# A change to a kernel

A Trainium2 kernel in Tile. Each change is traced through the code before it is run; then its result is given, and at the end why.

## The inputs

From the reference program:

~~~python
D_MODEL = 1024
BATCH = 1
SEQ = 256
DEPTH = 2
DEC_BATCH = 8
DEC_SEQ = 4
PAST_LEN = 1024
PAGE_SIZE = 128
HEAD_DIM = 64
MIX_WIDTH = D_MODEL
SGU_WIDTH = MIX_WIDTH // 4
SGU_GROUPS = 4
SGU_GROUP_DIM = SGU_WIDTH // SGU_GROUPS
ATT_WIDTH = MIX_WIDTH - SGU_WIDTH
N_ATT_HEADS = ATT_WIDTH // HEAD_DIM
DIL_PATTERNS = ((128, 1), (512, 4), (2048, 16))
HEADS_PER_PATTERN = N_ATT_HEADS // len(DIL_PATTERNS)
ROT_DIM = HEAD_DIM // 4
ROPE_THETA = 500000.0
CHUNK = 128
QBLOCK = 128
N_MEM = 256
MEM_HEADS = 4
MEM_HEAD_DIM = D_MODEL // MEM_HEADS
D_FF = 4 * D_MODEL
IN_COLS = 3 * ATT_WIDTH + 2 * SGU_WIDTH
DEEPNORM_ALPHA = (2 * DEPTH) ** 0.25
DEEPNORM_BETA = (8 * DEPTH) ** -0.25
LN_EPS = 1e-5
NEG = -1e30
kernel_name = 'hymba_style_dilated_attn_chunk_sgu_deepnorm_step'
_first_inputs = setup_inputs
_narrow_inputs = setup_inputs
~~~

The reference program's inputs, by name, type and shape:

~~~text
x_prompt: float32 [1, 256, 1024]
x_sample: float32 [8, 4, 1024]
cache_kv_w128: float32 [2, 8, 128, 2, 4, 64]
cache_kv_w512: float32 [2, 8, 512, 2, 4, 64]
cache_kv_w2048: float32 [2, 8, 1024, 2, 4, 64]
cache_mem_kv: float32 [2, 8, 256, 2, 4, 256]
mem_prompt: float32 [1, 256, 1024]
w_in: float32 [2, 1024, 2816]
sgu_ln_g: float32 [2, 256]
sgu_ln_b: float32 [2, 256]
w_spatial: float32 [2, 4, 128, 128]
b_spatial: float32 [2, 4, 128]
w_mix_out: float32 [2, 1024, 1024]
ln1_g: float32 [2, 1024]
ln1_b: float32 [2, 1024]
w_xq: float32 [2, 1024, 1024]
w_xkv: float32 [2, 1024, 2048]
w_xo: float32 [2, 1024, 1024]
ln2_g: float32 [2, 1024]
ln2_b: float32 [2, 1024]
w_up: float32 [2, 1024, 4096]
w_down: float32 [2, 4096, 1024]
ln3_g: float32 [2, 1024]
ln3_b: float32 [2, 1024]
~~~

## The kernel

This version passes the check below. Parts that the changes do not touch are left out, as marked.

~~~python
from contextlib import ExitStack
import numpy as np
import concourse.bass as bass
import concourse.tile as tile
from concourse import mybir
from concourse.bass_utils import run_bass_kernel_spmd
F32 = mybir.dt.float32
F32R = mybir.dt.float32r
AF = mybir.ActivationFunctionType
ALU = mybir.AluOpType
AX = mybir.AxisListType
D = 1024
SEQ = 256
NB = 8
NT = 4
NS = NB * NT
TOK = SEQ + NS
DEPTH = 2
PAST = 1024
KT = 8
ATT = 768
ALPHA = (2 * DEPTH) ** 0.25
EPS = 1e-5
NEG = -1e30
EXP_LN = "natural_log_exp_and_others"
GELU_C = float(np.sqrt(2.0 / np.pi))
C_ID, C_ONE, C_MQ, C_MD, C_BD, C_RC, C_RS, C_RP, C_END = 0, 128, 256, 1024, 1440, 1472, 1760, 2048, 2080
def constants():
    c = np.zeros((128, C_END), np.float32)
    c[:, C_ID:C_ID + 128] = np.eye(128)
    c[:, C_ONE:C_ONE + 128] = 1.0 / D
    dist = 128 + np.arange(128)[:, None] - np.arange(256)[None, :]
    for g, (win, dil) in enumerate(((128, 1), (512, 4), (2048, 16))):
        ok = (dist >= 0) & (dist <= win) & (dist % dil == 0)
        c[:, C_MQ + 256 * g:C_MQ + 256 * (g + 1)] = np.where(ok, 0.0, NEG)
    r = np.arange(128)
    t, b = r // 32, (r % 32) // 4
    c[:, C_MD:C_MD + 128] = np.where(np.arange(128)[None, :] >= t[:, None], 0.0, NEG)
    n = np.arange(32)
    nb, nt = n // 4, n % 4
    same = nb[None, :] == b[:, None]
    for g in range(3):
        seen = nt[None, :] <= t[:, None] if g == 0 else nt[None, :] == t[:, None]
        c[:, C_MD + 320 + 32 * g:C_MD + 352 + 32 * g] = np.where(same & seen, 0.0, NEG)
    c[:32, C_BD:C_BD + 32] = nb[:, None] == nb[None, :]
    pos = np.concatenate([np.arange(SEQ), PAST + np.tile(np.arange(NT), NB)]).astype(np.float32)
    inv = (500000.0 ** (-np.arange(8) / 8.0)).astype(np.float32)
    ang = (pos[:, None] * inv[None, :]).astype(np.float32).astype(np.float64)
    cos, sin = np.cos(ang).T, np.sin(ang).T
    c[:, C_RC:C_RC + TOK] = 1.0
    for h in (0, 64):
        c[h:h + 8, C_RC:C_RC + TOK] = cos
        c[h + 8:h + 16, C_RC:C_RC + TOK] = cos
        c[h:h + 8, C_RS:C_RS + TOK] = -sin
        c[h + 8:h + 16, C_RS:C_RS + TOK] = sin
    c[:, C_RP:C_RP + 32] = np.arange(128)[:, None] == nt[None, :]
    return c
class Null:
    def __getattr__(self, name):
        return self
    def __call__(self, *a, **k):
        return self
    def __getitem__(self, i):
        return self
    def __enter__(self):
        return self
    def __exit__(self, *a):
        return False
class Stream:
    def __init__(self, pool, nc, tag, shape, bufs, order, source, recording):
        self.pool, self.nc, self.tag, self.shape, self.bufs = pool, nc, tag, shape, bufs
        self.order, self.source, self.recording = order, source, recording
        self.issued, self.pos, self.tiles = 0, 0, {}
    def issue(self, n=1):
        if self.recording:
            return
        while n and self.issued < min(len(self.order), max(self.pos - 1, 0) + self.bufs):
            t = self.pool.tile(self.shape, F32, name=self.tag, tag=self.tag, bufs=self.bufs)
# ... lines 79 to 83 left out
    def request(self, key, ahead):
        i = self.pos
        self.pos += 1
        if self.recording:
            self.order.append(key)
            return self.pool.tile(self.shape, F32)
# ... lines 90 to 92 left out
class Tasks:
    def __init__(self):
        self.now = 0.0
        self.flags = {}
        self.bg = []
    def flag(self, name, latency=1200.0):
        self.flags[name] = self.now + latency
    def add(self, gen, prio=5, wait=None, delay=0.0):
        self.bg.append([prio, wait if wait else self.now + delay, gen])
        self.bg.sort(key=lambda e: e[0])
    def ready(self, e):
        return self.flags.get(e[1], 1e18) if isinstance(e[1], str) else e[1]
    def step(self, stall=False):
        todo = [e for e in self.bg if self.ready(e) <= self.now]
        if not todo:
            if not stall or not self.bg:
                return None
            todo = [min(self.bg, key=self.ready)]
            assert self.ready(todo[0]) < 1e17, "all tasks wait"
            self.now = self.ready(todo[0])
        e = todo[0]
# ... lines 114 to 123 left out
        return r[0]
    def run(self, main, rate, until=None):
        credit = 0.0
        for cost in main:
            credit = min(credit + cost * rate, 4000.0)
            while credit > 0:
                r = self.step()
                if r is None:
                    break
                credit -= r
            if until is not None and until in self.flags:
                break
    def drain(self):
        while self.bg:
            self.step(True)
def build(ctx, tc, I, O, worder, corder, recording):
    nc = tc.nc
    V, S, G, T = nc.vector, nc.scalar, nc.gpsimd, nc.tensor
    sb = ctx.enter_context(tc.tile_pool(name="sb", bufs=1))
    pp = ctx.enter_context(tc.tile_pool(name="pp", bufs=1, space=bass.MemoryType.PSUM))
    def slot(shape, dt=F32, name="slot"):
        return sb.tile(shape, dt, name=name, tag="slot", bufs=8)
    def etile(name="e", w=TOK):
        return sb.tile([128, w], F32, name=name, tag="e", bufs=6)
    def ptile(w, name="p3"):
        return sb.tile([128, w], F32, name=name, tag="p3", bufs=3)
    def small(w, name="sm"):
        return sb.tile([128, w], F32, name=name, tag="small", bufs=12)
    def lnt(name):
        return sb.tile([128, TOK], F32, name=name, tag="ln" + name)
    def stg(name="stg"):
        return sb.tile([128, 512], F32, name=name, tag="stg", bufs=2)
    def acc(name="acc"):
        return pp.tile([128, 512], F32, name=name, tag="acc", bufs=3)
    def tr(name="tr"):
        return pp.tile([128, 512], F32, name=name, tag="tr", bufs=3)
    def dec(name="dec"):
        return pp.tile([128, 512], F32, name=name, tag="dec", bufs=2)
    def wsrc(t, key):
        name, l, k0, c0 = key
        return [(t, I[name][l, k0:k0 + 1024, c0:c0 + 256].rearrange("(k p) n -> p k n", p=128))]
    def csrc(t, key):
        name, l, i, kv = key
        if name == "mem":
# ... lines 168 to 170 left out
        dst = t.rearrange("p (t c) -> p t c", t=4)
# ... lines 172 to 185 left out
        pos = 0
        done = 0
        parts = {}
    W = Weights()
    W.parts = {}
    def split_to(j):
        while W.done <= min(j, 2 * len(worder) - 1):
            k = W.done
            if k % 2 == 0:
                W.raw = ws.request(worder[k // 2], 1)
                cs.issue(1)
            raw = W.raw[:, :, 128 * (k % 2):128 * (k % 2) + 128]
            h = sb.tile([128, KT, 128], F32R, name="wh", tag="wh", bufs=3)
            lo = sb.tile([128, KT, 128], F32R, name="wl", tag="wl", bufs=3)
            S.activation(h, raw, AF.Copy)
            V.tensor_sub(lo, raw, h.bitcast(F32))
            W.parts[k] = (h, lo)
            W.done += 1
    def weights(n, key, look):
        i = W.pos
        W.pos += n
        if recording:
            for j in range(i, i + n):
                if j % 2 == 0:
                    worder.append(key)
            return [(nc, nc)] * n
        split_to(i + look)
        return [W.parts.pop(j) for j in range(i, i + n)]
    def mm3(ps, wt, H, L, k, first, last):
        wh, wl = wt
        T.matmul(ps, wh[:, k], H[:, k], start=first, stop=False)
        T.matmul(ps, wh[:, k], L[:, k], start=False, stop=False)
        T.matmul(ps, wl[:, k], H[:, k], start=False, stop=last)
    def linear(name, l, k0, tiles, H, L, N, evac, first_group=False):
        n = 0
        for i, c in enumerate(tiles):
            key = (name, l, k0, 256 * c)
            if i == 0 and first_group:
                pair = weights(2, key, 2)
                ps = [acc(), acc()]
                for k in range(KT):
                    for a in range(2):
                        mm3(ps[a][:, :N], pair[a], H, L, k, k == 0, k == KT - 1)
                tasks.now += 48 * (N * 0.4167 + 3)
                for a in range(2):
                    evac(2 * c + a, ps[a][:, :N])
                yield 48 * (N * 0.4167 + 3)
                continue
            for a in range(2):
                (wt,) = weights(1, key, 2)
                ps = acc()
                for k in range(KT):
                    mm3(ps[:, :N], wt, H, L, k, k == 0, k == KT - 1)
                tasks.now += 24 * (N * 0.4167 + 3)
                evac(2 * c + a, ps[:, :N])
                yield 24 * (N * 0.4167 + 3)
    const = sb.tile([128, C_END], F32, name="const")
    nc.sync.dma_start(out=const[:, 0:C_MQ], in_=I["const"][:, 0:C_MQ])
    ident = const[:, C_ID:C_ID + 128]
    ones = const[:, C_ONE:C_ONE + 128]
    mq = const[:, C_MQ:C_MQ + 768].rearrange("p (g k) -> p g k", g=3)
    md = const[:, C_MD:C_MD + 416]
# ... lines 248 to 258 left out
    lnr = sb.tile([96, 128], F32, name="lnr")
# ... lines 260 to 264 left out
    zq = sb.tile([128, 2304], F32, name="zq")
    zp = [sb.tile([128, 1184], F32, name=f"zp{i}") for i in range(2)]
    z2 = sb.tile([128, 640], F32, name="z2")
    zn = sb.tile([128, 2, 128], F32, name="zn")
# ... lines 269 to 272 left out
    V.memset(zn, 0.0)
    def diag(z, base, outer, n_outer, inner, n_inner, last=1):
        v = z[:, base:base + outer * n_outer] if base + outer * n_outer <= z.shape[1] else None
        assert v is not None
# ... lines 277 to 280 left out
    xres = sb.tile([128, KT, TOK], F32, name="xres")
    xH = slot([128, KT, TOK], F32R, name="xH")
    xL = slot([128, KT, TOK], F32R, name="xL")
    for n in range(KT):
        ps = tr()
# ... lines 286 to 290 left out
    tasks = Tasks()
    S.preload_act_table_set(EXP_LN)
    lnp = sb.tile([128, 96], F32, name="lnp")
    def norm_parameters():
        p0 = tr()
        T.transpose(p0[:, 0:96], lnr[0:96, :], ident[0:96, 0:96])
        S.copy(lnp, p0[:, 0:96])
        yield 110, 0
    def lncol(j, a, l, n):
        c = 32 * j + 16 * a + 8 * l + n
        return lnp[:, c:c + 1]
    def scaled_input():
        for n in range(KT):
            G.tensor_add(xres[:, n], xH[:, n].bitcast(F32), xL[:, n].bitcast(F32))
            G.tensor_scalar(xres[:, n], xres[:, n], ALPHA, None, op0=ALU.mult)
            yield 0, 2000
    tasks.add(scaled_input(), 6, delay=10000)
    tasks.add(norm_parameters(), 6, delay=30000)
    class LN:
        def __init__(self):
            self.s, self.q, self.c = lnt("s"), lnt("q"), lnt("c")
            self.done, self.centered = [], False
            self.sums = []
        def sums_of(self, n):
            e = etile("sq")
            S.activation(e, xres[:, n], AF.Square)
            if n == 7:
                self.e7 = e
                return
            self.sums.append((xres[:, n], e))
            if len(self.sums) == 2:
                (x0, e0), (x1, e1) = self.sums
                G.tensor_add(self.s, x0, x1)
                G.tensor_add(self.q, e0, e1)
            elif len(self.sums) > 2:
                G.tensor_add(self.s, self.s, xres[:, n])
                G.tensor_add(self.q, self.q, e)
        def add(self, n, ps):
            V.tensor_add(xres[:, n], xres[:, n], ps)
            if self.centered:
                self.shift()
                self.sums_of(n)
            else:
                self.done.append(n)
            if n == 1:
                G.tensor_add(self.s, xres[:, 0], xres[:, 1])
                tasks.add(self.center(), 0, delay=1500)
# ... lines 338 to 348 left out
        def shift(self):
            if self.next < KT:
                k = self.next
                G.tensor_sub(xres[:, k], xres[:, k], self.c)
                self.next += 1
        def finish(self, j, l, H, L, last=None, flag=None):
            pd, pq = tr(), tr()
            T.matmul(pd[:, :TOK], ones, self.s, start=True, stop=False)
            T.matmul(pq[:, :TOK], ones, self.q, start=True, stop=False)
            T.matmul(pd[:, :TOK], ones, xres[:, 7], start=False, stop=True)
            T.matmul(pq[:, :TOK], ones, self.e7, start=False, stop=True)
            self.pd, self.pq = pd[:, :TOK], pq[:, :TOK]
            yield from self.apply(j, l, H, L, last)
            if flag:
                tasks.flag(flag, 0.0)
        def apply(self, j, l, H, L, last=None):
            yield 2000, 0
            m2, rstd = self.c, self.q
            S.activation(m2, self.pd, AF.Square)
            S.activation(self.s, self.pd, AF.Copy)
            V.scalar_tensor_tensor(out=m2, in0=self.pq, scalar=EPS, in1=m2, op0=ALU.add, op1=ALU.subtract)
            S.activation(m2, m2, AF.Ln)
            S.activation(rstd, m2, AF.Exp, scale=-0.5)
            yield 0, 2500
            y = {}
            for i in range(KT + 2):
                if i < KT:
                    y[i] = etile("y")
                    if i in (0, 1, 4):
                        V.tensor_sub(y[i], xres[:, i], self.pd)
                    else:
                        G.tensor_sub(y[i], xres[:, i], self.s)
                n = i - 1
                if 0 <= n < KT:
                    V.scalar_tensor_tensor(out=y[n], in0=y[n], scalar=lncol(j, 0, l, n), in1=rstd,
                                           op0=ALU.mult, op1=ALU.mult)
                    dst = H if last is None else last
                    S.activation(dst[:, n], y[n], AF.Identity, bias=lncol(j, 1, l, n))
                n = i - 2
                if n >= 0 and last is None:
                    V.scalar_tensor_tensor(out=L[:, n], in0=y[n], scalar=lncol(j, 1, l, n),
                                           in1=H[:, n].bitcast(F32), op0=ALU.add, op1=ALU.subtract)
                    G.tensor_scalar(xres[:, n], y.pop(n), lncol(j, 1, l, n), ALPHA, op0=ALU.add, op1=ALU.mult)
                yield 0, 900
    def gelu2(dst, ps):
        e = etile("ge")
        S.activation(e, ps, AF.Square)
        V.tensor_scalar(e, e, 0.044715 * GELU_C, GELU_C, op0=ALU.mult, op1=ALU.add)
        V.tensor_mul(e, e, ps)
        S.activation(e, e, AF.Tanh)
        V.scalar_tensor_tensor(out=dst, in0=e, scalar=1.0, in1=ps, op0=ALU.add, op1=ALU.mult)
    SWAP = list(range(8, 16)) + list(range(8)) + list(range(16, 32))
    def rope(dst, ps):
        e, f = etile("ro"), etile("ro")
        V.stream_shuffle(out=f, in_=ps, mask=SWAP)
        V.tensor_mul(e, ps, rope_c)
        G.tensor_mul(f, f, rope_s)
        G.tensor_add(dst, e, f)
    P_OUT = ["kv_w128_prompt", "kv_w512_prompt", "kv_w2048_prompt"]
    S_OUT = ["kv_w128_sample", "kv_w512_sample", "kv_w2048_sample"]
    def layer(l, xH, xL):
        tasks.flags.clear()
        flag = tasks.flag
        qT = slot([128, 6, TOK], name="qT")
        kT = slot([128, 6, TOK], name="kT")
        vn = slot([128, 2304], name="vn")
        misc = slot([128, 2304], name="misc")
        vs = vn[0:32, 1536:2304]
        u2 = misc[:, 0:576].rearrange("p (a t) -> p a t", a=2)
        gg = misc[:, 576:1152].rearrange("p (a t) -> p a t", a=2)
        gn = misc[:, 1152:1920].rearrange("p (a t) -> p a t", a=3)
        sgb = sb.tile([128, 2, 256], F32, name="sgb")
# ... lines 421 to 424 left out
        bsp = sb.tile([128, 2, 128], F32, name="bsp")
# ... lines 426 to 428 left out
        wst = sb.tile([128, 4, 128], F32, name="wst")
        wbd = sb.tile([32, 4, 32], F32, name="wbd")
        def spatial_weights():
            wm = wsn.rearrange("p (g s) -> p g s", g=4)
            G.affine_select(out=wm, in_=wm, pattern=[[0, 4], [-1, 128]], compare_op=ALU.is_ge,
                            fill=0.0, base=0, channel_multiplier=1)
            ps = tr()
            for g in range(4):
                T.transpose(ps[:, 128 * g:128 * g + 128], wsn[:, 128 * g:128 * g + 128], ident)
            S.copy(wst.rearrange("p g t -> p (g t)"), ps)
            yield 450, 2500
            ps = tr()
            T.matmul(ps[0:32, 0:128], const[:, C_RP:C_RP + 32],
                     wst[:, :, None, 0:4].to_broadcast([128, 4, 8, 4]), start=True, stop=True)
            V.tensor_mul(wbd, ps[0:32, 0:128].rearrange("p (g t) -> p g t", g=4),
                         bd[:, None, :].to_broadcast([32, 4, 32]))
            yield 300, 0
        def evac_in(n, ps):
            if n >= 20:
                gelu2(gg[:, n - 20], ps)
                flag(f"gate{n - 20}")
                if n == 21:
                    S.preload_act_table_set(EXP_LN)
            elif n >= 18:
                gelu2(u2[:, n - 18], ps)
            elif n < 6:
                rope(qT[:, n], ps)
                flag(f"q{n}", 3500)
            elif n < 12:
                rope(kT[:, n - 6], ps)
                flag(f"k{n - 6}", 3500)
            else:
                g, a = divmod(n - 12, 2)
                vt[g, a] = etile("vt")
                S.copy(vt[g, a], ps)
                flag(f"v{n - 12}")
        vt = {}
        def natural(g, kv):
# ... lines 467 to 472 left out
            p4 = ps.rearrange("p (t c) -> p t c", t=2)
            if kv:
                dst = vn[:, 0:1536].rearrange("p (t c) -> p t c", t=2)[:, :, 256 * g:256 * g + 256]
            else:
                dst = stg().rearrange("p (t c) -> p t c", t=2)
            S.copy(dst, p4)
            o = O[P_OUT[g]]
            if g == 0:
                nc.sync.dma_start(out=o[l, 0, :, kv].rearrange("p h d -> p (h d)"), in_=dst[:, 1])
            else:
                nc.sync.dma_start(out=o[l, 0, :, kv].rearrange("(t p) h d -> p t (h d)", p=128), in_=dst)
            yield 450, 0
            ps = tr()
            for a in range(2):
                T.transpose(ps[0:32, 128 * a:128 * a + 128], src(a)[:, 256:288], ident)
            if kv:
                dst = vs[:, 256 * g:256 * g + 256]
            else:
                dst = sb.tile([32, 256], F32, name="ks", tag="ks", bufs=1)
            V.tensor_copy(dst, ps[0:32, 0:256])
            nc.sync.dma_start(out=O[S_OUT[g]][l, :, :, kv].rearrange("b t h d -> (b t) (h d)"), in_=dst)
            if kv:
                flag(f"vn{g}")
            yield 220, 0
        att = {}
        def gate_norm():
            yield "gate1"
            ps = tr()
            for tt in range(2):
                for a in range(2):
                    T.transpose(ps[:, 256 * tt + 128 * a:256 * tt + 128 * a + 128],
                                gg[:, a, 128 * tt:128 * tt + 128], ident)
            S.activation(gn[:, 0:2], ps.rearrange("p (t c) -> p t c", t=2), AF.Copy, scale=0.5)
            ps = tr()
            for a in range(2):
                T.transpose(ps[0:32, 128 * a:128 * a + 128], gg[:, a, 256:288], ident)
            S.activation(gn[0:32, 2], ps[0:32, 0:256], AF.Copy, scale=0.5)
            yield 700, 2000
            mv = small(6, "mv")
            for i in range(3):
                p = 128 if i < 2 else 32
                st = small(6, "st")
                V.bn_stats(out=st[0:p], in_=gn[0:p, i])
                V.bn_aggr(out=mv[0:p, 2 * i:2 * i + 2], in_=st[0:p])
                rs = small(2, "rs")
                V.tensor_scalar(rs[0:p, 0:1], mv[0:p, 2 * i + 1:2 * i + 2], EPS, None, op0=ALU.add)
                S.activation(rs[0:p, 0:1], rs[0:p, 0:1], AF.Ln)
                S.activation(rs[0:p, 1:2], rs[0:p, 0:1], AF.Exp, scale=-0.5)
                V.tensor_scalar(gn[0:p, i], gn[0:p, i], mv[0:p, 2 * i:2 * i + 1], rs[0:p, 1:2],
                                op0=ALU.subtract, op1=ALU.mult)
                G.tensor_mul(gn[0:p, i], gn[0:p, i], sgb[0:p, 0])
                G.tensor_add(gn[0:p, i], gn[0:p, i], sgb[0:p, 1])
                yield 0, 500
            nc.sync.dma_start(out=O["chunk_v_sample"][l].rearrange("b t c -> (b t) c"), in_=gn[0:32, 2])
            flag("gn", 3000)
        def sgu():
            H, L = att["H"], att["L"]
# ... lines 530 to 610 left out
        def unit_transpose(cu):
            kt = sb.tile([128, 8, 128], F32, name="kt", tag="kt", bufs=2)
# ... lines 613 to 622 left out
        def decode_scores():
# ... lines 624 to 626 left out
            def score(g, i, kt):
                if g == 0:
                    for b4 in range(4):
                        b = 4 * i + b4
                        for pr in range(2):
                            T.matmul(sc[:, 0:128], zq[:, 256 * b + 128 * pr:256 * b + 128 * pr + 128],
                                     kt[:, 2 * b4 + pr], start=(b == 0 and pr == 0), stop=False,
                                     skip_group_check=True)
                elif g == 1:
                    for pr in range(2):
                        for t in range(4):
                            c = 256 * i + 128 * pr + 32 * t
                            T.matmul(sc[32 * t:32 * t + 32, 128:256], zq[:, c:c + 32], kt[:, 2 * t + pr],
                                     start=False, stop=False, skip_group_check=True)
                else:
                    for b2 in range(2):
                        for pr in range(2):
                            for t in range(4):
                                c = 256 * (2 * i + b2) + 128 * pr + 32 * t
                                T.matmul(sc[32 * t:32 * t + 32, 256:320], zq[:, c:c + 32],
                                         kt[:, 2 * t + pr, 64 * b2:64 * b2 + 64],
                                         start=False, stop=False, skip_group_check=True)
# ... lines 649 to 688 left out
            s2 = sb.tile([128, 2, 64], F32, name="s2")
# ... lines 690 to 703 left out
            pn = sb.tile([32, 3, 128], F32, name="pn")
# ... lines 705 to 710 left out
        def decode_pv():
# ... lines 712 to 738 left out
            at = sb.tile([128, 6, 32], F32, name="at")
# ... lines 740 to 754 left out
            H, L = att["H"], att["L"]
            S.activation(H[:, 0:6, 256:288], at, AF.Copy)
            V.tensor_sub(L[:, 0:6, 256:288], at, H[:, 0:6, 256:288].bitcast(F32))
        def prompt_all():
            for p in range(2):
                for g in range(3):
                    yield f"k{2 * g + p}"
                    yield f"q{2 * g + p}"
                yield from prompt_scores(p)
# ... lines 764 to 768 left out
        tasks.add(prompt_all(), 3)
        tasks.add(gate_norm(), 4)
        tasks.add(spatial_weights(), 6, delay=25000)
        tasks.run(linear("w_in", l, 0, [3, 0, 4, 1, 5, 2, 9, 10, 6, 7, 8], xH, xL, TOK, evac_in, True), 1.5)
        att["H"] = slot([128, KT, TOK], F32R, name="attH")
        att["L"] = slot([128, KT, TOK], F32R, name="attL")
        flag("att", 0)
        tasks.add(sgu(), 6, "gn")
        tasks.add(prompt_pv(0), 3, "pt0")
        tasks.add(prompt_pv(1), 3, "pt1")
        tasks.drain()
        mem_nat = slot([128, 2, D], name="mem_nat")
        nc.sync.dma_start(out=mem_nat, in_=I["mem_prompt"][0].rearrange("(a p) d -> p a d", p=128))
        memH = slot([128, KT, 256], F32R, name="memH")
        memL = slot([128, KT, 256], F32R, name="memL")
        def mem_in():
            for n2 in range(4):
                ps = tr()
                for j in range(4):
                    n, a = 2 * n2 + j // 2, j % 2
                    T.transpose(ps[:, 128 * j:128 * j + 128], mem_nat[:, a, 128 * n:128 * n + 128], ident)
                p3 = ps.rearrange("p (n t) -> p n t", n=2)
                S.activation(memH[:, 2 * n2:2 * n2 + 2], p3, AF.Copy)
                V.tensor_sub(memL[:, 2 * n2:2 * n2 + 2], p3, memH[:, 2 * n2:2 * n2 + 2].bitcast(F32))
                yield 450, 0
        tasks.add(mem_in(), delay=12000)
        ln = LN()
        tasks.run(linear("w_mix_out", l, 0, range(4), att["H"], att["L"], TOK, ln.add), 0.3)
        xH = slot([128, KT, TOK], F32R, name="xH")
        xL = slot([128, KT, TOK], F32R, name="xL")
        tasks.add(ln.finish(0, l, xH, xL, flag="x1"), 0, delay=1200)
        kTm = slot([128, 8, 256], name="kTm")
        vm = slot([128, 2, D], name="vm")
        mt_out = O["mem_kv_prompt"][l, 0].rearrange("(t p) v h d -> p t v h d", p=128)
        def mem_natural(h, kv, src):
            ps = tr()
            for t in range(2):
                for a in range(2):
                    T.transpose(ps[:, 256 * t + 128 * a:256 * t + 128 * a + 128],
                                src[a][:, 128 * t:128 * t + 128], ident)
            p3 = ps.rearrange("p (t c) -> p t c", t=2)
            if kv:
                S.copy(vm[:, :, 256 * h:256 * h + 256], p3)
                if h == 3:
                    nc.sync.dma_start(out=mt_out[:, :, 1].rearrange("p t h d -> p t (h d)"), in_=vm)
            else:
                s = stg().rearrange("p (t c) -> p t c", t=2)
                S.copy(s, p3)
                nc.sync.dma_start(out=mt_out[:, :, 0, h], in_=s)
            if kv:
                flag(f"vm{h}")
            yield 450, 0
        vtm = {}
        def evac_kv(n, ps):
            if n < 8:
                S.copy(kTm[:, n], ps)
                if n % 2:
                    flag(f"km{n // 2}")
            else:
                vtm[n] = etile("vtm", 256)
                S.copy(vtm[n], ps)
                if n % 2:
                    tasks.add(mem_natural((n - 8) // 2, 1, [vtm.pop(n - 1), vtm.pop(n)]), 3, delay=1200)
        kv_main = linear("w_xkv", l, 0, range(8), memH, memL, 256, evac_kv)
        tasks.run(kv_main, 0.3, until="x1")
        qx = slot([128, KT, TOK], name="qx")
        def evac_q(n, ps):
            S.copy(qx[:, n], ps)
            flag(f"qx{n}")
        tasks.run(linear("w_xq", l, 0, range(4), xH, xL, TOK, evac_q), 0.3)
        ox = {"H": slot([128, KT, TOK], F32R, name="oxH"), "L": slot([128, KT, TOK], F32R, name="oxL")}
        def cross_prompt(h):
            yield f"km{h}"
# ... lines 842 to 876 left out
                V.tensor_sub(ox["L"][:, n, 0:256], o[:, 0:256], ox["H"][:, n, 0:256].bitcast(F32))
                yield 850, 0
        def cross_decode():
# ... lines 880 to 885 left out
            def score(b, mt, kt):
                for kd in range(2):
                    for h in range(4):
                        c = 128 * b + 32 * h
                        T.matmul(sc[32 * h:32 * h + 32, 128 * mt:128 * mt + 128], zp[kd][:, c:c + 32],
                                 kt[:, 2 * h + kd], start=(b == 0 and mt == 0 and kd == 0),
                                 stop=(b == 7 and kd == 1), skip_group_check=True)
            for b in range(8):
                for mt in range(2):
                    kt = unit_transpose(cs.request(("mem", l, 2 * b + mt, 0), 1))
                    cost = 900
                    if pend:
                        score(*pend.pop())
                        cost = 1450
                    pend.append((b, mt, kt))
                    yield cost, 700
            score(*pend.pop())
            p = ptile(256, "mp")
            m = small(4, "mm")
            V.reduce_max(m[:, 0:1], sc[:, 0:256], axis=AX.X)
            V.tensor_scalar(m[:, 0:1], m[:, 0:1], -0.0625, None, op0=ALU.mult)
            S.activation(p, sc[:, 0:256], AF.Exp, bias=m[:, 0:1], scale=0.0625, accum_out=m[:, 1:2])
            yield 500, 2000
            V.reciprocal(m[:, 2:3], m[:, 1:2])
# ... lines 910 to 934 left out
            H = ox["H"].rearrange("p (h k) t -> p h k t", k=2)[:, :, :, 256:288]
            L = ox["L"].rearrange("p (h k) t -> p h k t", k=2)[:, :, :, 256:288]
# ... lines 937 to 939 left out
        def lane(h0):
            yield from cross_prompt(h0)
            yield from cross_prompt(h0 + 2)
        tasks.add(cross_decode(), 1)
        tasks.add(lane(0), 2)
        tasks.add(lane(1), 2)
        tasks.run(kv_main, 2.0)
        tasks.drain()
        ln = LN()
        tasks.run(linear("w_xo", l, 0, range(4), ox["H"], ox["L"], TOK, ln.add), 0.3)
        xH = slot([128, KT, TOK], F32R, name="xH")
        xL = slot([128, KT, TOK], F32R, name="xL")
        tasks.add(ln.finish(1, l, xH, xL), 0, delay=1200)
        for h in range(4):
            tasks.add(mem_natural(h, 0, [kTm[:, 2 * h], kTm[:, 2 * h + 1]]))
        tasks.drain()
        hid = {}
        def up(j):
            H = slot([128, KT, TOK], F32R, name="hH")
            L = slot([128, KT, TOK], F32R, name="hL")
            hid[j] = (H, L)
            def evac(n, ps):
                n -= 8 * j
                r = etile("r")
                S.activation(r, ps, AF.Relu)
                S.activation(H[:, n], r, AF.Square)
                V.tensor_mul(r, r, r)
                V.tensor_sub(L[:, n], r, H[:, n].bitcast(F32))
            tasks.run(linear("w_up", l, 0, range(4 * j, 4 * j + 4), xH, xL, TOK, evac, j == 0), 0.3)
        def down(j):
            H, L = hid.pop(j)
            if j < 3:
                def evac(n, ps):
                    V.tensor_add(xres[:, n], xres[:, n], ps)
            else:
                evac = ln.add
            tasks.run(linear("w_down", l, 1024 * j, range(4), H, L, TOK, evac), 0.3)
        ln = LN()
        up(0)
        up(1)
        down(0)
        up(2)
        down(1)
        up(3)
        down(2)
        down(3)
        if l < DEPTH - 1:
            xH = slot([128, KT, TOK], F32R, name="xH")
            xL = slot([128, KT, TOK], F32R, name="xL")
            tasks.add(ln.finish(2, l, xH, xL), 0, delay=1200)
            tasks.drain()
            return xH, xL
        y = slot([128, KT, TOK], name="yT")
        tasks.add(ln.finish(2, l, None, None, y), 0, delay=1200)
        tasks.drain()
        for i in range(2):
            for tt in range(3):
                p, c = (128, 128 * tt) if tt < 2 else (32, 256)
                ps = tr()
                for j in range(4):
                    T.transpose(ps[0:p, 128 * j:128 * j + 128], y[:, 4 * i + j, c:c + p], ident)
                s = stg()
                (S.copy if tt % 2 else V.tensor_copy)(s[0:p], ps[0:p])
                if tt < 2:
                    dst = O["y_prompt"][0, 128 * tt:128 * tt + 128, 512 * i:512 * i + 512]
                else:
                    dst = O["y_sample"].rearrange("b t d -> (b t) d")[:, 512 * i:512 * i + 512]
                nc.sync.dma_start(out=dst, in_=s[0:p])
        return None, None
    for l in range(DEPTH):
        xH, xL = layer(l, xH, xL)
_INS = ["x_prompt", "x_sample", "cache_kv_w128", "cache_kv_w512", "cache_kv_w2048", "cache_mem_kv", "mem_prompt",
        "w_in", "sgu_ln_g", "sgu_ln_b", "w_spatial", "b_spatial", "w_mix_out", "ln1_g", "ln1_b",
        "w_xq", "w_xkv", "w_xo", "ln2_g", "ln2_b", "w_up", "w_down", "ln3_g", "ln3_b"]
_OUTS = [("y_prompt", (1, SEQ, D)), ("y_sample", (NB, NT, D)),
         ("kv_w128_prompt", (DEPTH, 1, 128, 2, 4, 64)), ("kv_w512_prompt", (DEPTH, 1, SEQ, 2, 4, 64)),
         ("kv_w2048_prompt", (DEPTH, 1, SEQ, 2, 4, 64)), ("mem_kv_prompt", (DEPTH, 1, 256, 2, 4, 256)),
         ("kv_w128_sample", (DEPTH, NB, NT, 2, 4, 64)), ("kv_w512_sample", (DEPTH, NB, NT, 2, 4, 64)),
         ("kv_w2048_sample", (DEPTH, NB, NT, 2, 4, 64)), ("chunk_v_sample", (DEPTH, NB, NT, 256))]
def kernel(**inputs):
# ... lines 1020 to 1023 left out
    I = {n: nc.dram_tensor(n, a.shape, mybir.dt.from_np(a.dtype), kind="ExternalInput").ap()
         for n, a in arrays.items()}
    O = {n: nc.dram_tensor("out_" + n, s, F32, kind="ExternalOutput").ap() for n, s in _OUTS}
    worder, corder = [], []
    none = Null()
    with ExitStack() as ctx:
        build(ctx, none, {n: none for n in I}, {n: none for n in O}, worder, corder, True)
    with tile.TileContext(nc) as tc, ExitStack() as ctx:
        build(ctx, tc, I, O, worder, corder, False)
    r = run_bass_kernel_spmd(nc, [arrays], core_ids=[0])
    return tuple(r.results[0]["out_" + n] for n, _ in _OUTS)
~~~

## The check

Each version is built for the chip and then run in the instruction-level simulator with its race detector on. The run must end, and the outputs must be finite and agree with the reference within bounds. A version can fail by a data race, a semaphore race, a deadlock, NaN or inf, wrong values, a read of memory that it has not written, or a refusal by the build. The simulator fills memory that was never written with NaN and refuses most reads of bytes that still belong to an earlier tile. Tile gives a tile its slot at its first write; tiles of one tag take their slots in the order in which the code first writes them, while other ready work may be reordered; a deadlock over slots is found when the kernel is built. The race detector takes semaphore waits and drains, with what follows from them, as order. Queue order serves between TensorE's matmuls and transposes, except in the row-tile case below; on another engine it does not order a compute instruction's write after an earlier compute instruction's read, whatever the distance. It also counts as data races, when nothing orders them, two engines on one PSUM bank and 32-partition quadrant, reads included; two matmuls from different row tiles of one tiling mode into one bank and quadrant; and two Pool instructions in which different Q7 cores both read or both write the same 16 partitions, the cores being counted from each operand's start partition. A wait on an engine's compute instruction covers its earlier compute instructions. Most reads of SBUF or PSUM bytes last written under another tensor's name are refused, padding included.

## Change 1, to the kernel above

~~~diff
--- before.py
+++ after.py
@@ -23,6 +23,7 @@
 EPS = 1e-5
 NEG = -1e30
 EXP_LN = "natural_log_exp_and_others"
+FOLDED = 2
 GELU_C = float(np.sqrt(2.0 / np.pi))
 C_ID, C_ONE, C_MQ, C_MD, C_BD, C_RC, C_RS, C_RP, C_END = 0, 128, 256, 1024, 1440, 1472, 1760, 2048, 2080
 def constants():
@@ -216,29 +217,33 @@
         T.matmul(ps, wh[:, k], H[:, k], start=first, stop=False)
         T.matmul(ps, wh[:, k], L[:, k], start=False, stop=False)
         T.matmul(ps, wl[:, k], H[:, k], start=False, stop=last)
-    def linear(name, l, k0, tiles, H, L, N, evac, first_group=False):
-        n = 0
+    def linear(name, l, k0, tiles, H, L, N, evac, first_group=False, norm=None, folded=0):
         for i, c in enumerate(tiles):
             key = (name, l, k0, 256 * c)
-            if i == 0 and first_group:
+            h, lo, cols = (norm.H, norm.L, TOK + 2) if i < folded else (H, L, N)
+            if i == 0 and first_group or i in (0, folded) and folded:
                 pair = weights(2, key, 2)
                 ps = [acc(), acc()]
                 for k in range(KT):
                     for a in range(2):
-                        mm3(ps[a][:, :N], pair[a], H, L, k, k == 0, k == KT - 1)
-                tasks.now += 48 * (N * 0.4167 + 3)
-                for a in range(2):
-                    evac(2 * c + a, ps[a][:, :N])
-                yield 48 * (N * 0.4167 + 3)
-                continue
+                        mm3(ps[a][:, :cols], pair[a], h, lo, k, k == 0, k == KT - 1)
+            else:
+                pair = None
             for a in range(2):
-                (wt,) = weights(1, key, 2)
-                ps = acc()
-                for k in range(KT):
-                    mm3(ps[:, :N], wt, H, L, k, k == 0, k == KT - 1)
+                if pair is None:
+                    (wt,) = weights(1, key, 2)
+                    p = acc()
+                    for k in range(KT):
+                        mm3(p[:, :cols], wt, h, lo, k, k == 0, k == KT - 1)
+                else:
+                    p = ps[a]
                 tasks.now += 24 * (N * 0.4167 + 3)
-                evac(2 * c + a, ps[:, :N])
-                yield 24 * (N * 0.4167 + 3)
+                if i < folded:
+                    evac(2 * c + a, *norm.fold(p))
+                else:
+                    evac(2 * c + a, p[:, :N], None)
+                if pair is None or a:
+                    yield 24 * (N * 0.4167 + 3) * (2 if pair else 1)
     const = sb.tile([128, C_END], F32, name="const")
     nc.sync.dma_start(out=const[:, 0:C_MQ], in_=I["const"][:, 0:C_MQ])
     ident = const[:, C_ID:C_ID + 128]
@@ -307,25 +312,47 @@
     tasks.add(scaled_input(), 6, delay=10000)
     tasks.add(norm_parameters(), 6, delay=30000)
     class LN:
-        def __init__(self):
+        def __init__(self, j, l, fold=True):
             self.s, self.q, self.c = lnt("s"), lnt("q"), lnt("c")
             self.done, self.centered = [], False
             self.sums = []
+            self.j, self.l = j, l
+            self.H = None
+            self.folds = fold
+        def fold_input(self, n):
+            if self.H is None:
+                self.H = slot([128, KT, TOK + 2], F32R, name="fH")
+                self.L = slot([128, KT, TOK + 2], F32R, name="fL")
+                gb = lnp[:, 32 * self.j:32 * self.j + 32].rearrange("p (a l n) -> p n a l", a=2, l=2)[:, :, :, self.l]
+                S.activation(self.H[:, :, TOK:], gb, AF.Copy)
+                V.tensor_sub(self.L[:, :, TOK:], gb, self.H[:, :, TOK:].bitcast(F32))
+            g = lncol(self.j, 0, self.l, n)
+            S.activation(self.H[:, n, :TOK], xres[:, n], AF.Copy, scale=g)
+            V.scalar_tensor_tensor(out=self.L[:, n, :TOK], in0=xres[:, n], scalar=g,
+                                   in1=self.H[:, n, :TOK].bitcast(F32), op0=ALU.mult, op1=ALU.subtract)
+        def fold(self, ps):
+            w = small(2, "fw")
+            V.tensor_copy(w, ps[:, TOK:TOK + 2])
+            e = etile("fy")
+            V.scalar_tensor_tensor(out=e, in0=self.s, scalar=w[:, 0:1], in1=ps[:, :TOK],
+                                   op0=ALU.mult, op1=ALU.subtract)
+            V.scalar_tensor_tensor(out=e, in0=e, scalar=-1.0, in1=self.q, op0=ALU.mult, op1=ALU.mult)
+            return e, w[:, 1:2]
         def sums_of(self, n):
+            if self.folds:
+                self.fold_input(n)
             e = etile("sq")
             S.activation(e, xres[:, n], AF.Square)
-            if n == 7:
-                self.e7 = e
-                return
             self.sums.append((xres[:, n], e))
             if len(self.sums) == 2:
                 (x0, e0), (x1, e1) = self.sums
                 G.tensor_add(self.s, x0, x1)
                 G.tensor_add(self.q, e0, e1)
             elif len(self.sums) > 2:
-                G.tensor_add(self.s, self.s, xres[:, n])
-                G.tensor_add(self.q, self.q, e)
-        def add(self, n, ps):
+                eng = V if n == 7 else G
+                eng.tensor_add(self.s, self.s, xres[:, n])
+                eng.tensor_add(self.q, self.q, e)
+        def add(self, n, ps, bias):
             V.tensor_add(xres[:, n], xres[:, n], ps)
             if self.centered:
                 self.shift()
@@ -351,44 +378,34 @@
                 k = self.next
                 G.tensor_sub(xres[:, k], xres[:, k], self.c)
                 self.next += 1
-        def finish(self, j, l, H, L, last=None, flag=None):
+        def stats(self):
             pd, pq = tr(), tr()
-            T.matmul(pd[:, :TOK], ones, self.s, start=True, stop=False)
-            T.matmul(pq[:, :TOK], ones, self.q, start=True, stop=False)
-            T.matmul(pd[:, :TOK], ones, xres[:, 7], start=False, stop=True)
-            T.matmul(pq[:, :TOK], ones, self.e7, start=False, stop=True)
-            self.pd, self.pq = pd[:, :TOK], pq[:, :TOK]
-            yield from self.apply(j, l, H, L, last)
-            if flag:
-                tasks.flag(flag, 0.0)
-        def apply(self, j, l, H, L, last=None):
-            yield 2000, 0
+            T.matmul(pd[:, :TOK], ones, self.s, start=True, stop=True)
+            T.matmul(pq[:, :TOK], ones, self.q, start=True, stop=True)
             m2, rstd = self.c, self.q
-            S.activation(m2, self.pd, AF.Square)
-            S.activation(self.s, self.pd, AF.Copy)
-            V.scalar_tensor_tensor(out=m2, in0=self.pq, scalar=EPS, in1=m2, op0=ALU.add, op1=ALU.subtract)
+            S.activation(self.s, pd[:, :TOK], AF.Copy)
+            S.activation(m2, pd[:, :TOK], AF.Square)
+            V.scalar_tensor_tensor(out=m2, in0=pq[:, :TOK], scalar=EPS, in1=m2, op0=ALU.add, op1=ALU.subtract)
             S.activation(m2, m2, AF.Ln)
             S.activation(rstd, m2, AF.Exp, scale=-0.5)
-            yield 0, 2500
-            y = {}
+        def apply(self, H, L=None, last=False):
+            j, l, y = self.j, self.l, {}
             for i in range(KT + 2):
                 if i < KT:
                     y[i] = etile("y")
-                    if i in (0, 1, 4):
-                        V.tensor_sub(y[i], xres[:, i], self.pd)
-                    else:
-                        G.tensor_sub(y[i], xres[:, i], self.s)
+                    (V if i in (0, 1, 4) else G).tensor_sub(y[i], xres[:, i], self.s)
                 n = i - 1
                 if 0 <= n < KT:
-                    V.scalar_tensor_tensor(out=y[n], in0=y[n], scalar=lncol(j, 0, l, n), in1=rstd,
+                    V.scalar_tensor_tensor(out=y[n], in0=y[n], scalar=lncol(j, 0, l, n), in1=self.q,
                                            op0=ALU.mult, op1=ALU.mult)
-                    dst = H if last is None else last
-                    S.activation(dst[:, n], y[n], AF.Identity, bias=lncol(j, 1, l, n))
+                    if H is not None:
+                        S.activation(H[:, n], y[n], AF.Identity, bias=lncol(j, 1, l, n))
                 n = i - 2
-                if n >= 0 and last is None:
-                    V.scalar_tensor_tensor(out=L[:, n], in0=y[n], scalar=lncol(j, 1, l, n),
-                                           in1=H[:, n].bitcast(F32), op0=ALU.add, op1=ALU.subtract)
-                    G.tensor_scalar(xres[:, n], y.pop(n), lncol(j, 1, l, n), ALPHA, op0=ALU.add, op1=ALU.mult)
+                if n >= 0 and not last:
+                    if L is not None:
+                        V.scalar_tensor_tensor(out=L[:, n], in0=y[n], scalar=lncol(j, 1, l, n),
+                                               in1=H[:, n].bitcast(F32), op0=ALU.add, op1=ALU.subtract)
+                    G.tensor_scalar(xres[:, n], y[n], lncol(j, 1, l, n), ALPHA, op0=ALU.add, op1=ALU.mult)
                 yield 0, 900
     def gelu2(dst, ps):
         e = etile("ge")
@@ -406,7 +423,7 @@
         G.tensor_add(dst, e, f)
     P_OUT = ["kv_w128_prompt", "kv_w512_prompt", "kv_w2048_prompt"]
     S_OUT = ["kv_w128_sample", "kv_w512_sample", "kv_w2048_sample"]
-    def layer(l, xH, xL):
+    def layer(l, xH, xL, norm):
         tasks.flags.clear()
         flag = tasks.flag
         qT = slot([128, 6, TOK], name="qT")
@@ -443,7 +460,9 @@
             V.tensor_mul(wbd, ps[0:32, 0:128].rearrange("p (g t) -> p g t", g=4),
                          bd[:, None, :].to_broadcast([32, 4, 32]))
             yield 300, 0
-        def evac_in(n, ps):
+        def evac_in(n, ps, bias):
+            if bias is not None:
+                V.tensor_scalar(ps, ps, bias, None, op0=ALU.add)
             if n >= 20:
                 gelu2(gg[:, n - 20], ps)
                 flag(f"gate{n - 20}")
@@ -769,7 +788,8 @@
         tasks.add(prompt_all(), 3)
         tasks.add(gate_norm(), 4)
         tasks.add(spatial_weights(), 6, delay=25000)
-        tasks.run(linear("w_in", l, 0, [3, 0, 4, 1, 5, 2, 9, 10, 6, 7, 8], xH, xL, TOK, evac_in, True), 1.5)
+        tasks.run(linear("w_in", l, 0, [3, 0, 4, 1, 5, 2, 9, 10, 6, 7, 8], xH, xL, TOK, evac_in, norm is None,
+                         norm, 0 if norm is None else FOLDED), 1.5)
         att["H"] = slot([128, KT, TOK], F32R, name="attH")
         att["L"] = slot([128, KT, TOK], F32R, name="attL")
         flag("att", 0)
@@ -792,11 +812,15 @@
                 V.tensor_sub(memL[:, 2 * n2:2 * n2 + 2], p3, memH[:, 2 * n2:2 * n2 + 2].bitcast(F32))
                 yield 450, 0
         tasks.add(mem_in(), delay=12000)
-        ln = LN()
+        ln = LN(0, l)
         tasks.run(linear("w_mix_out", l, 0, range(4), att["H"], att["L"], TOK, ln.add), 0.3)
-        xH = slot([128, KT, TOK], F32R, name="xH")
-        xL = slot([128, KT, TOK], F32R, name="xL")
-        tasks.add(ln.finish(0, l, xH, xL, flag="x1"), 0, delay=1200)
+        ln.stats()
+        qx = slot([128, KT, TOK], name="qx")
+        def evac_q(n, ps, bias):
+            S.activation(qx[:, n], ps, AF.Identity, bias=bias)
+            flag(f"qx{n}")
+        tasks.add(ln.apply(None), 0)
+        tasks.run(linear("w_xq", l, 0, range(4), None, None, TOK, evac_q, norm=ln, folded=4), 0.3)
         kTm = slot([128, 8, 256], name="kTm")
         vm = slot([128, 2, D], name="vm")
         mt_out = O["mem_kv_prompt"][l, 0].rearrange("(t p) v h d -> p t v h d", p=128)
@@ -819,7 +843,7 @@
                 flag(f"vm{h}")
             yield 450, 0
         vtm = {}
-        def evac_kv(n, ps):
+        def evac_kv(n, ps, bias):
             if n < 8:
                 S.copy(kTm[:, n], ps)
                 if n % 2:
@@ -829,13 +853,6 @@
                 S.copy(vtm[n], ps)
                 if n % 2:
                     tasks.add(mem_natural((n - 8) // 2, 1, [vtm.pop(n - 1), vtm.pop(n)]), 3, delay=1200)
-        kv_main = linear("w_xkv", l, 0, range(8), memH, memL, 256, evac_kv)
-        tasks.run(kv_main, 0.3, until="x1")
-        qx = slot([128, KT, TOK], name="qx")
-        def evac_q(n, ps):
-            S.copy(qx[:, n], ps)
-            flag(f"qx{n}")
-        tasks.run(linear("w_xq", l, 0, range(4), xH, xL, TOK, evac_q), 0.3)
         ox = {"H": slot([128, KT, TOK], F32R, name="oxH"), "L": slot([128, KT, TOK], F32R, name="oxL")}
         def cross_prompt(h):
             yield f"km{h}"
@@ -943,54 +960,58 @@
         tasks.add(cross_decode(), 1)
         tasks.add(lane(0), 2)
         tasks.add(lane(1), 2)
-        tasks.run(kv_main, 2.0)
+        tasks.run(linear("w_xkv", l, 0, [0, 4, 1, 5, 2, 6, 3, 7], memH, memL, 256, evac_kv), 2.0)
         tasks.drain()
-        ln = LN()
+        ln = LN(1, l)
         tasks.run(linear("w_xo", l, 0, range(4), ox["H"], ox["L"], TOK, ln.add), 0.3)
+        ln.stats()
         xH = slot([128, KT, TOK], F32R, name="xH")
         xL = slot([128, KT, TOK], F32R, name="xL")
-        tasks.add(ln.finish(1, l, xH, xL), 0, delay=1200)
+        tasks.add(ln.apply(xH, xL), 0)
         for h in range(4):
             tasks.add(mem_natural(h, 0, [kTm[:, 2 * h], kTm[:, 2 * h + 1]]))
-        tasks.drain()
         hid = {}
         def up(j):
             H = slot([128, KT, TOK], F32R, name="hH")
             L = slot([128, KT, TOK], F32R, name="hL")
             hid[j] = (H, L)
-            def evac(n, ps):
+            def evac(n, ps, bias):
                 n -= 8 * j
                 r = etile("r")
-                S.activation(r, ps, AF.Relu)
+                if bias is None:
+                    S.activation(r, ps, AF.Relu)
+                else:
+                    S.activation(r, ps, AF.Relu, bias=bias)
                 S.activation(H[:, n], r, AF.Square)
                 V.tensor_mul(r, r, r)
                 V.tensor_sub(L[:, n], r, H[:, n].bitcast(F32))
-            tasks.run(linear("w_up", l, 0, range(4 * j, 4 * j + 4), xH, xL, TOK, evac, j == 0), 0.3)
+            tasks.run(linear("w_up", l, 0, range(4 * j, 4 * j + 4), xH, xL, TOK, evac, norm=ln,
+                             folded=0 if j else FOLDED), 0.6)
         def down(j):
             H, L = hid.pop(j)
             if j < 3:
-                def evac(n, ps):
+                def evac(n, ps, bias):
                     V.tensor_add(xres[:, n], xres[:, n], ps)
             else:
                 evac = ln.add
             tasks.run(linear("w_down", l, 1024 * j, range(4), H, L, TOK, evac), 0.3)
-        ln = LN()
         up(0)
         up(1)
         down(0)
         up(2)
         down(1)
         up(3)
+        ln = LN(2, l, l < DEPTH - 1)
         down(2)
         down(3)
+        ln.stats()
         if l < DEPTH - 1:
             xH = slot([128, KT, TOK], F32R, name="xH")
             xL = slot([128, KT, TOK], F32R, name="xL")
-            tasks.add(ln.finish(2, l, xH, xL), 0, delay=1200)
-            tasks.drain()
-            return xH, xL
+            tasks.add(ln.apply(xH, xL), 0)
+            return xH, xL, ln
         y = slot([128, KT, TOK], name="yT")
-        tasks.add(ln.finish(2, l, None, None, y), 0, delay=1200)
+        tasks.add(ln.apply(y, last=True), 0)
         tasks.drain()
         for i in range(2):
             for tt in range(3):
@@ -1005,9 +1026,10 @@
                 else:
                     dst = O["y_sample"].rearrange("b t d -> (b t) d")[:, 512 * i:512 * i + 512]
                 nc.sync.dma_start(out=dst, in_=s[0:p])
-        return None, None
+        return None, None, None
+    norm = None
     for l in range(DEPTH):
-        xH, xL = layer(l, xH, xL)
+        xH, xL, norm = layer(l, xH, xL, norm)
 _INS = ["x_prompt", "x_sample", "cache_kv_w128", "cache_kv_w512", "cache_kv_w2048", "cache_mem_kv", "mem_prompt",
         "w_in", "sgu_ln_g", "sgu_ln_b", "w_spatial", "b_spatial", "w_mix_out", "ln1_g", "ln1_b",
         "w_xq", "w_xkv", "w_xo", "ln2_g", "ln2_b", "w_up", "w_down", "ln3_g", "ln3_b"]
~~~

### Trace

1. The diff in order:
   - `FOLDED = 2` is added.
   - `linear` takes `norm` and `folded`. It reads `norm.H/norm.L` with 290 columns for the first tiles and pairs two acc banks at i = 0 and at i = folded.
   - `LN` gains `fold_input` (two tiles of tag slot, [128,8,290] F32R) and `fold` (a small tile and an e tile). Block 7 joins the sums on V.
   - `finish` is split into `stats` (emitted at once, two tr banks) and `apply` (a background task).
   - `evac_in`, `evac_q`, `evac_kv` and the `up`/`down` evacs take a bias.
   - w_xq is fully folded and moves ahead of w_xkv. The w_xkv tile order changes and its `until="x1"` run goes.
   - The drain before `up` and the drain before layer 0 returns are removed. `up` runs at rate 0.6.

2. Algebra of the fold. The product is W^T(g·x), with columns 288 and 289 giving W^T g and W^T b. `fold` forms e = s·w0 − ps, then e·(−1)·q, which is (ps − mean·W^T g)·rstd. `stats` leaves the mean in `self.s` and rstd in `self.q`. The bias is w1. The sign and the terms agree.

3. Are the gamma and beta columns picked correctly? `lncol` uses 32j + 16a + 8l + n. The view `"p (a l n) -> p n a l"` indexed at `self.l` gives [128, 8, 2], gamma first, which matches `self.H[:, :, TOK:]`. `lnp` is filled by `norm_parameters`, which has a delay of 30000. One w_in run advances `now` by about 22·2952 = 64944, and a drain follows it, so `lnp` is written before the first LN.

4. Operands and banks. 290 fp32 columns take 1160 bytes, below one 2048-byte bank. `fold` has one PSUM tensor input, `ps[:, :TOK]`, beside SBUF `self.s`. The Trainium skill on PSUM allows a VectorE instruction only one PSUM tensor input, so this holds. In `evac_in` with a bias, `ps` is the SBUF tile e, so the in-place add is legal, and the G operations in `rope` still read only SBUF. The second read in `stats`, `pq`, is also a single PSUM input.

5. Could the slot tag deadlock with eight buffers?
   - At w_mix_out: attH, attL, mem_nat, memH, memL, fH, fL make 7, and qx makes 8. kTm follows once att is dead.
   - In the cross phase: memH, memL, qx, kTm, vm, oxH, oxL make 7.
   - At w_xo: oxH, oxL, kTm, fH, fL, xH, xL make 7. Then hH and hL take the ox slots, whose last matmuls precede them.
   - At layer 1, of the tiles in the printed lines: fH, fL, xH, xL, qT, kT, vn, misc make 8. attH waits only for w_in.

   No cycle shows in the printed lines. A slot grows from 9216 to 9280 bytes, which is small.

6. The recording pass and layer 0. With `norm=None, folded=0`, `i in (0, folded) and folded` is 0, so the pairing falls to `first_group`, and `norm is None` keeps it. `norm.H` is never touched there. In w_xq, folded = 4 covers every tile, so `None, None` as H and L is never indexed. This part is sound.

7. Next, who writes xH before `up(0)` reads it? Before the change, `ln.finish(1, l, xH, xL)` was followed by `tasks.drain()`, so all ten `apply` trips were emitted before the first w_up matmul. Now `tasks.add(ln.apply(xH, xL), 0)` only queues a generator, and the trips are emitted from inside `tasks.run(...)` between yields of `linear`. Trip i writes `H[:, i-1]` and `L[:, i-2]`, so block 7 of H needs trip 8 and block 7 of L needs trip 9.

8. Main yields before the first unfolded tile, with FOLDED = 2:
   - i = 0 is a pair and yields once, at a = 1, after `now` has moved 5904.
   - i = 1 yields twice, each after 2952.
   - i = 2 enters the pair branch and emits mm3 for k = 0..7 on `xH`, `xL` before any yield.

   So only three visits to the background queue come before every block of xH and xL is read.

9. How many trips do three visits emit? Each trip ends in `yield 0, 900`. `step` is partly left out, so the treatment of the second number cannot be quoted. `ready`, the test `self.ready(e) <= self.now`, and the `yield cost, latency` shape throughout indicate that the task is held for 900. Then a visit emits one trip, plus more only if other tasks move `now`. In `up(0)` the other tasks are four `mem_natural` generators, 450 each. If their cost also advances `now`, 1800 allows two extra trips. That gives trips 0, 1, 2 on the first visit, then 3, then 4. H holds blocks 0..3 and L blocks 0..2, while the matmuls read 0..7.

10. Does the higher rate close this? The credit at the first yield is 5904·0.6 = 3542, and `apply` costs 0, so credit does not bind. The hold of 900 does, and `if r is None: break` ends the visit. Nothing in `linear`, `weights` or `up` drains the queue or waits on a flag at i == folded. The old `flag="x1"` protection covered only the first norm and is gone.

11. Layer 1 shows the same hole. Layer 0 returns with `apply` of LN(2) queued, and w_in reaches i = 2 after three visits. `spatial_weights` waits 25000 and prompt work waits on flags with latency 3500, so little moves `now`. Only early blocks of xH are emitted there too.

12. Would Tile order those reads after the later writes? It records dependencies in traced order. A matmul traced before the write of `xH[:, 7]` gets no edge from it, and the later write becomes a write after that read. The tile already has a slot from block 0, so its unwritten blocks hold bytes of the slot's earlier tile or never-written memory. The simulator refuses either.

13. Do the other deferred writes matter? `apply(None)` of LN(0) is emptied by the drain before w_xo. The xres updates of LN(1) have 14 visits in `up(0)` and `up(1)` before `down(0)` adds to xres. Both are in time. `center` is left out and is not judged.

14. Weighing. Algebra, bank rules and slot counts hold. The access that fails is the unfolded w_up matmul at i = 2 in layer 0, which reads xH/xL blocks whose writes are not yet emitted. w_in in layer 1 follows. It is independent of the hardware schedule but rests on `step` honouring the 900 hold. The forecast is a refused read of unwritten or foreign tile bytes.

Verdict before the run: it reads memory that it has not written, or goes out of bounds (chance of passing: 21 in 100).

### Result

The version read memory that it had not written, or went out of bounds.

~~~text
RuntimeError: Attempt to read data for sbuf tensor xL_3993 (id: 437) accessed memory that's potentially conflicting with
  - oxL_2520 (line 146, 
~~~

## Trying a fix

Steps 7 to 9 and 12 found it: `xL_3993` is read at `i == folded` with blocks unwritten, whose bytes are still `oxL_2520`'s. The message is cut after `line 146`. Step 11's w_in has the same slip, so the wait belongs in `linear`, covering both.

~~~diff
--- before.py
+++ after.py
@@ -221,4 +221,6 @@
         for i, c in enumerate(tiles):
             key = (name, l, k0, 256 * c)
+            while folded and i == folded and not norm.applied:
+                tasks.step(True)
             h, lo, cols = (norm.H, norm.L, TOK + 2) if i < folded else (H, L, N)
             if i == 0 and first_group or i in (0, folded) and folded:
@@ -320,4 +322,5 @@
             self.H = None
             self.folds = fold
+            self.applied = False
         def fold_input(self, n):
             if self.H is None:
@@ -408,4 +411,5 @@
                     G.tensor_scalar(xres[:, n], y[n], lncol(j, 1, l, n), ALPHA, op0=ALU.add, op1=ALU.mult)
                 yield 0, 900
+            self.applied = True
     def gelu2(dst, ps):
         e = etile("ge")
~~~

All ten trips are now emitted before the first unfolded matmul, in w_up and in layer 1's w_in, while the folded tiles keep their early start. `apply` never waits on a flag, so `step(True)` always finds a finite ready time. Slots stay at eight: xH and xL take the dead ox pair. The remaining risk is the unprinted part of `step` and `center`, or a fault that this read hid; a pass is likelier than not. Chance of passing: 77 in 100.

The patched version passed the check.

The pass confirms that emitting every `apply` trip before `i == folded` closes the fault; no chip ran the patched version. The patch cures it. It gives up spreading the later trips between the unfolded tiles. One loop serves w_up and layer 1's w_in; neither was tested alone. In the forecast, "xH and xL take the dead ox pair" is shown for `xL` and `oxL` alone.

## Why change 1 failed

Tile orders a read only after writes traced before it, and the check refuses most reads of bytes last written under another tensor's name. Before the change `tasks.drain()` emitted all trips first. That the reader is w_up in layer 0 is likely; the message names no reader. A chip would be harmed: by the code, the products would take stale blocks (not run).

The trace in hindsight. The forecast before the run was right, by the true cause; steps 7 to 9 decided it. Recounts agree: 1 + 2 yields before tile 2, 6 + 8 = 14 visits in `up(0)` and `up(1)`, and after trips 0 to 4, H 0..3 and L 0..2.

Step 5 is false in "hH and hL take the ox slots": the message puts `xL` on bytes of `oxL`, so at least that slot went to `xL`. The verdict does not rest on it.

Step 9 guesses at `step`, which is partly left out. The failing run settles that too few trips were emitted, not how many. Step 11's second place, w_in in layer 1, was likely not reached by that run; the patched version waits there by the same loop and passes.

To carry over. When a drain is replaced by a queued generator, count the trips that are emitted before the first reader, of which one yield may let through none or several, and compare them with the trips needed to write every block it reads; Tile orders a read only after writes traced before it.
